# A change to a kernel

A Trainium2 kernel in Tile. Each change is traced through the code before it is run; then its result is given, and at the end why.

## The inputs

From the reference program:

~~~python
D_MODEL = 1024
BATCH = 1
SEQ = 2048
DEPTH = 1
DEC_BATCH = 8
DEC_SEQ = 1
PAST_LEN = 2048
PAGE_SIZE = 128
N_HEADS = 8
N_KV_HEADS = 2
HEAD_DIM = 64
GROUP = N_HEADS // N_KV_HEADS
ATTN_W = N_HEADS * HEAD_DIM
KV_W = N_KV_HEADS * HEAD_DIM
CONV_CH = D_MODEL - ATTN_W
MIX_W = ATTN_W + CONV_CH
IN_W = ATTN_W + 2 * KV_W + 2 * CONV_CH
CONV_WIDTH = 31
WINDOW = 128
BLOCK = 128
N_BUCKETS = 32
MAX_DISTANCE = WINDOW
N_META = 16
D_FF = 4 * D_MODEL
EPS = 1e-6
kernel_name = "hymba_swa_sink_conformer_conv_decoder_step"
_drawn_inputs = setup_inputs
def setup_inputs(seed: int = 0) -> dict:
    key = jax.random.key(seed)
    ks = jax.random.split(key, 20)
    f = jnp.float32
    nrm = lambda k, shape, sc: jax.random.normal(k, shape, f) * sc
    return {
        'x_prompt': nrm(ks[0], (BATCH, SEQ, D_MODEL), 1.0),
        'x_sample': nrm(ks[1], (DEC_BATCH, DEC_SEQ, D_MODEL), 1.0),
        'cache_k': nrm(ks[2], (DEPTH, DEC_BATCH, WINDOW, N_KV_HEADS, HEAD_DIM), 1.0),
        'cache_v': nrm(ks[3], (DEPTH, DEC_BATCH, WINDOW, N_KV_HEADS, HEAD_DIM), 1.0),
        'state_conv': nrm(ks[4], (DEPTH, DEC_BATCH, CONV_WIDTH - 1, CONV_CH), 0.5),
        'meta_tokens': nrm(ks[5], (N_META, D_MODEL), 1.0),
        'rel_bias': nrm(ks[6], (N_BUCKETS, N_HEADS), 0.5),
        'norm1_g': 1.0 + nrm(ks[7], (DEPTH, D_MODEL), 0.02),
        'w_in': nrm(ks[8], (DEPTH, D_MODEL, IN_W), D_MODEL ** -0.5),
        'attn_sinks': nrm(ks[9], (DEPTH, N_HEADS), 0.5),
        'conv_w': nrm(ks[10], (DEPTH, CONV_WIDTH, CONV_CH), CONV_WIDTH ** -0.5),
        'conv_b': nrm(ks[11], (DEPTH, CONV_CH), 0.02),
        'conv_ln_g': 1.0 + nrm(ks[12], (DEPTH, CONV_CH), 0.02),
        'conv_ln_b': nrm(ks[13], (DEPTH, CONV_CH), 0.02),
        'w_out': nrm(ks[14], (DEPTH, MIX_W, D_MODEL), MIX_W ** -0.5),
        'norm2_g': 1.0 + nrm(ks[15], (DEPTH, D_MODEL), 0.02),
        'w_up': nrm(ks[16], (DEPTH, D_MODEL, D_FF), D_MODEL ** -0.5),
        'w_down': nrm(ks[17], (DEPTH, D_FF, D_MODEL), D_FF ** -0.5),
        'norm_f_g': 1.0 + nrm(ks[18], (D_MODEL,), 0.02),
    }
def setup_inputs(seed=0):
    import zlib
    import numpy as np
    out = dict(_drawn_inputs(seed))
    spreads = {}
    factors = {'norm1_g': 2.726,
     'attn_sinks': 23.185,
     'conv_b': 3.195,
     'conv_ln_g': 15.09,
     'conv_ln_b': 39.698,
     'norm2_g': 9.615,
     'norm_f_g': 25.254}
    for name, (base, spread) in spreads.items():
        noise = np.random.default_rng([zlib.crc32(name.encode()), seed]).standard_normal(out[name].shape)
        drawn = base * np.exp(spread * noise) if base else spread * noise
        out[name] = __import__('jax').numpy.asarray(drawn.astype(out[name].dtype))
    for name, factor in factors.items():
        out[name] = (out[name] * factor).astype(out[name].dtype)
    return out
~~~

## The kernel

This version passes the check below.

~~~python
from contextlib import ExitStack
import concourse.bass as bass
import concourse.tile as tile
from concourse import mybir
from concourse.masks import make_identity
F32 = mybir.dt.float32
F32R = mybir.dt.float32r
AF = mybir.ActivationFunctionType
ALU = mybir.AluOpType
PSUM = bass.MemoryType.PSUM
D = 1024
SEQ = 2048
NMETA = 16
NSMP = 8
HD = 64
NH = 8
WIN = 128
CW = 31
EPS = 1e-6
NEG = -1.0e30
PT = [384, 448, 448, 448, 320]
BQ = [128, 112, 112, 112, 80]
NT = len(PT)
RT = [PT[i] + (NSMP if i == NT - 1 else 0) for i in range(NT)]
TI = [RT[i] + (NMETA if i == 0 else 0) for i in range(NT)]
OFF = [TI[i] - RT[i] for i in range(NT)]
XO = [8 * sum(TI[:i]) for i in range(NT)]
YO = [8 * sum(RT[:i]) for i in range(NT)]
TM = max(TI)
TS = max(TM, CW - 1 + TI[0])
EW = 384
S_IN, S_OUT, S_FF = 0, 14, 22
NSLAB_W = 86
G1, G2, GF, CWT, CB, LG, LB, SK, SKR = 0, 8, 16, 24, 148, 152, 156, 160, 168
NSMALL = 169
HR = [slice(0, HD), slice(HD, 2 * HD)]
STEP = "step"
class Background:
    def __init__(self, clock):
        self.clock = clock
        self.gens = []
    def add(self, gen, first=False):
        if first:
            self.gens.insert(0, gen)
        else:
            self.gens.append(gen)
        return gen
    def step(self, budget):
        t0 = self.clock[0]
        for g in list(self.gens):
            while True:
                if self.clock[0] - t0 >= budget:
                    return
                try:
                    r = next(g)
                except StopIteration:
                    self.gens.remove(g)
                    break
                if r is STEP:
                    break
    def drain(self, gens=None):
        while any(g in self.gens for g in gens) if gens is not None else self.gens:
            self.step(DRAIN)
def trunk(tc, x_in, w_all, smalls, rel, ck, cv, sconv, y_out, kv_out, ck_out, cv_out, up_out, us_out):
    nc = tc.nc
    with ExitStack() as ctx:
        cp = ctx.enter_context(tc.tile_pool(name="cp", bufs=1))
        tp = ctx.enter_context(tc.tile_pool(name="tp", bufs=NSLOT))
        tm = ctx.enter_context(tc.tile_pool(name="tm", bufs=NTMP))
        sl = ctx.enter_context(tc.tile_pool(name="sl", bufs=3))
        at = ctx.enter_context(tc.tile_pool(name="at", bufs=1))
        dr = ctx.enter_context(tc.tile_pool(name="dr", bufs=1, space=bass.MemoryType.DRAM))
        pm = ctx.enter_context(tc.tile_pool(name="pm", bufs=3, space=PSUM))
        pa = ctx.enter_context(tc.tile_pool(name="pa", bufs=2, space=PSUM))
        p1 = ctx.enter_context(tc.tile_pool(name="p1", bufs=1, space=PSUM))
        clock = [0.0]
        def dcost(ap, extra=0.0):
            n = 1
            for s in ap.shape[1:]:
                n *= s
            clock[0] += n / 960.0 + 0.07 + extra
        def tt(out, a, b, op):
            dcost(out)
            return nc.vector.tensor_tensor(out, a, b, op=op)
        def stt(out, a, s, b, op0, op1):
            dcost(out, 0.06)
            return nc.vector.scalar_tensor_tensor(out, a, s, b, op0=op0, op1=op1)
        def ts(out, a, s1, s2, op0, op1=None):
            dcost(out)
            if op1 is None:
                return nc.vector.tensor_scalar(out, a, s1, None, op0=op0)
            return nc.vector.tensor_scalar(out, a, s1, s2, op0=op0, op1=op1)
        def recip(out, a):
            dcost(out)
            clock[0] += out.shape[-1] * 0.0054
            return nc.vector.reciprocal(out, a)
        def act(out, a, f, bias=0.0, scale=1.0, accum_out=None):
            if accum_out is None:
                return nc.scalar.activation(out, a, f, bias=bias, scale=scale)
            return nc.scalar.activation(out, a, f, bias=bias, scale=scale, accum_out=accum_out)
        def cpy(out, a):
            return nc.scalar.copy(out, a)
        def f(ap):
            return ap.bitcast(F32)
        def slot(dt=F32):
            t = tp.tile([128, TS], dt, tag="t", name="t")
            return t
        def tmp(dt=F32):
            t = tm.tile([128, TM], dt, tag="m", name="m")
            return t
        def misc():
            t = p1.tile([128, 512], F32, tag="st", name="st")
            return t
        def mm(out, lhsT, rhs, start, stop):
            return nc.tensor.matmul(out, lhsT, rhs, start=start, stop=stop)
        sm = cp.tile([128, NSMALL], F32, name="sm")
        nc.sync.dma_start(sm, smalls)
        relt = tp.tile([128, TM], F32, tag="t", name="relt")
        nc.sync.dma_start(relt[:33, :8 + EW], rel)
        idn = cp.tile([128, 128], F32, name="idn")
        make_identity(nc, idn)
        one = tmp()
        nc.vector.memset(one[:, :128], 1.0)
        ones = cp.tile([128, 128], F32R, name="ones")
        nc.vector.tensor_copy(ones, one[:, :128])
        epst = cp.tile([128, 1], F32, name="epst")
        nc.vector.memset(epst, EPS)
        sq0 = cp.tile([128, 1], F32, name="sq0")
        act(sq0, epst, AF.Sqrt)
        bias = cp.tile([128, NH, 256], F32, name="bias")
        scr = dr.tile([128, NH, EW], F32, name="scr")
        slabs = []
        nslab_total = NT * NSLAB_W
        order = []
        native = set()
        pos = {"dma": 0, "split": 0}
        raws = {}
        split = {}
        def dma_slab():
            k = pos["dma"]
            if k >= len(order):
                return
            if k in native:
                tag = ("raw", "whi", "wlo")[k % 3]
                r = sl.tile([128, 8, 128], F32, tag=tag, name="wnat", bufs=NRAW if tag == "raw" else NSPL)
            else:
                r = sl.tile([128, 8, 128], F32, tag="raw", name="raw", bufs=NRAW)
            nc.sync.dma_start(r, w_all[order[k]].rearrange("p (k m) -> p k m", k=8))
            raws[k] = r
            pos["dma"] += 1
        def split_slab():
            k = pos["split"]
            if k >= len(order):
                return
            while pos["dma"] <= k:
                dma_slab()
            if k in native:
                split[k] = (raws.pop(k), None)
                pos["split"] += 1
                return
            r = raws.pop(k)
            hi = sl.tile([128, 8, 128], F32R, tag="whi", name="whi", bufs=NSPL)
            lo = sl.tile([128, 8, 128], F32R, tag="wlo", name="wlo", bufs=NSPL)
            cpy(hi, r)
            tt(lo, r, f(hi), ALU.subtract)
            split[k] = (hi, lo)
            pos["split"] += 1
        pend = []
        def flush():
            while pend:
                pend.pop(0)()
        bg = Background(clock)
        cur = [0]
        def pe_step(hi, lo, n, evac, budget, late=False, parts=1):
            k = cur[0]
            cur[0] += 1
            while pos["split"] <= min(k + LA, len(order) - 1):
                split_slab()
            while pos["dma"] < min(k + LA + 1 + NRAW, len(order)):
                dma_slab()
            flush_now = late
            if flush_now:
                flush()
            wh, wl = split.pop(k)
            ps = pm.tile([128, 512], F32, tag="mm", name="mm")
            o = ps[:, :n]
            seq = []
            if lo is None:
                seq = [(wh, hi, c) for c in range(8)]
            elif late:
                for c in range(8):
                    seq += [(wh, hi, c), (wh, lo, c), (wl, hi, c)]
            else:
                for c in range(8):
                    seq += [(wh, hi, c), (wh, lo, c)]
                seq += [(wl, hi, c) for c in range(8)]
            cut = [len(seq) * (p + 1) // parts for p in range(parts)]
            for j, (w, a, c) in enumerate(seq):
                mm(o, w[:, c, :], a[c], j == 0, j == len(seq) - 1)
                if j + 1 == cut[0]:
                    old = list(pend)
                    pend.clear()
                    for e in old:
                        e()
                if j + 1 in cut:
                    bg.step(budget / parts)
            pend.append(lambda: evac(ps))
        def colsum(a, n):
            hi = tmp(F32R)
            lo = tmp(F32R)
            cpy(hi[:, :n], a[:, :n])
            tt(lo[:, :n], a[:, :n], f(hi[:, :n]), ALU.subtract)
            ps = misc()
            mm(ps[:, :n], ones, hi[:, :n], True, False)
            mm(ps[:, :n], ones, lo[:, :n], False, True)
            return ps
        def norm_stats(chunks, n, ready=None):
            ssum = None
            prev = None
            for c in range(8):
                while ready is not None and not ready(c):
                    yield STEP
                sq = tmp()
                act(sq[:, :n], chunks[c][:, :n], AF.Square)
                yield
                if c == 0:
                    prev = sq
                elif c == 1:
                    ssum = tm.tile([128, TM], F32, tag="ss", name="ss", bufs=2)
                    tt(ssum[:, :n], prev[:, :n], sq[:, :n], ALU.add)
                else:
                    tt(ssum[:, :n], ssum[:, :n], sq[:, :n], ALU.add)
                yield
            ps = colsum(ssum, n)
            yield STEP
            rt = tmp()
            act(rt[:, :n], ps[:, :n], AF.Sqrt, bias=epst, scale=1.0 / D)
            rs = tm.tile([128, TM], F32, tag="rs", name="rs", bufs=2)
            recip(rs[:, :n], rt[:, :n])
            yield rs
        def run_stats(gen, box):
            for r in gen:
                if r is None or r is STEP:
                    yield r
                else:
                    box.append(r)
        def norm_split(chunks, n, gcol, hi, lo, ready=None):
            box = []
            yield from run_stats(norm_stats(chunks, n, ready), box)
            rs = box[0]
            prev = None
            if lo is None:
                for c in range(8):
                    h = slot()
                    stt(h[:, :n], chunks[c][:, :n], sm[:, gcol + c:gcol + c + 1], rs[:, :n], ALU.mult, ALU.mult)
                    hi.append(h)
                    yield
                return
            def fin(p):
                c, h = p
                tt(lo[c][:, :n], h[:, :n], f(hi[c][:, :n]), ALU.subtract)
            for c in range(8):
                h = tmp()
                stt(h[:, :n], chunks[c][:, :n], sm[:, gcol + c:gcol + c + 1], rs[:, :n], ALU.mult, ALU.mult)
                hi.append(slot(F32R))
                lo.append(slot(F32R))
                cpy(hi[c][:, :n], h[:, :n])
                yield
                if prev is not None:
                    fin(prev)
                    yield
                prev = (c, h)
            fin(prev)
        st = [dict() for _ in range(NT)]
        def load_x(i):
            ch = []
            for c in range(8):
                t = slot()
                (nc.sync if i == 0 else nc.gpsimd).dma_start(t[:, :TI[i]], x_in[:, XO[i] + c * TI[i]:XO[i] + (c + 1) * TI[i]])
                ch.append(t)
            return ch
        def norm1_gen(i):
            x = load_x(i)
            yield STEP
            st[i]["h1h"], st[i]["h1l"] = [], (None if i < NAT else [])
            yield from norm_split(x, TI[i], G1, st[i]["h1h"], st[i]["h1l"])
        hist = {}
        def win_alloc(i):
            n = TI[i]
            s = st[i]
            if i == 0:
                k0 = slot(F32R)
                k1 = slot(F32R)
                kl = slot(F32R)
                vt = slot()
                s["kh"], s["kl"], s["vt"], s["ko"] = [k0[:, :n], k1[:, :n]], kl[:, :n], vt[:, :n], 0
                s["u"] = []
                for c in range(4):
                    t = slot()
                    nc.vector.memset(t[:, :CW - 1], 0.0)
                    s["u"].append(t[:, :CW - 1 + n])
            else:
                kk = at.tile([128, 3, 128 + TM], F32R, tag="kk", name="kk")
                vt = at.tile([128, 128 + TM], F32, tag="vt", name="vt")
                s["kh"], s["kl"], s["vt"], s["ko"] = [kk[:, 0], kk[:, 1]], kk[:, 2], vt[:, :], 128
                s["kk"] = kk
                u = at.tile([128, 4, CW - 1 + TM], F32, tag="u", name="u")
                s["u"] = [u[:, c, :] for c in range(4)]
            s["q"] = {}
        def win_evac(i, m):
            n = TI[i]
            s = st[i]
            last = i == NT - 1
            if m < 8:
                c = m // 2
                if m % 2 == 0:
                    def ev(ps):
                        sg = tmp()
                        act(sg[:, :n], ps[:, :n], AF.Sigmoid)
                        s["sg"] = sg
                else:
                    def ev(ps):
                        u = s["u"][c]
                        if i > 0:
                            cpy(u[:, :CW - 1], st[i - 1]["uh"][:, c, :])
                        tt(u[:, CW - 1:CW - 1 + n], ps[:, :n], s["sg"][:, :n], ALU.mult)
                        if c == 0:
                            uh = at.tile([128, 4, CW - 1], F32, tag="uh", name="uh", bufs=2)
                            s["uh"] = uh
                        e = CW - 1 + OFF[i] + PT[i]
                        cpy(s["uh"][:, c, :], u[:, e - (CW - 1):e])
                        s.setdefault("udone", []).append(c)
                        if c == 3 and last:
                            nc.gpsimd.dma_start(up_out, s["uh"])
            elif m == 8:
                def ev(ps):
                    o = s["ko"]
                    if i > 0:
                        p = st[i - 1]["khist"]
                        cpy(s["kk"][:, :, :128], f(p))
                    for kv in range(2):
                        hr, xr = HR[kv], HR[1 - kv]
                        kh = s["kh"][kv][:, o:o + n]
                        cpy(kh[hr], ps[hr, :n])
                        cpy(kh[xr], ps[hr, :n])
                        tt(s["kl"][hr, o:o + n], ps[hr, :n], f(kh[hr]), ALU.subtract)
                    e = o + OFF[i] + PT[i]
                    if last:
                        e0 = OFF[i] + PT[i]
                        kvo = at.tile([128, 2, 128 + NSMP], F32, tag="kvo", name="kvo")
                        s["kvo"] = kvo
                        cpy(kvo[:, 0, :], ps[:, e0 - 128:e0 + NSMP])
                    else:
                        kn = at.tile([128, 3, 128], F32R, tag="khist", name="khist")
                        if i > 0:
                            cpy(kn, f(s["kk"][:, :, e - 128:e]))
                        else:
                            cpy(kn[:, 0, :], f(s["kh"][0][:, e - 128:e]))
                            cpy(kn[:, 1, :], f(s["kh"][1][:, e - 128:e]))
                            cpy(kn[:, 2, :], f(s["kl"][:, e - 128:e]))
                        s["khist"] = kn
            elif m == 9:
                def ev(ps):
                    o = s["ko"]
                    if i > 0:
                        cpy(s["vt"][:, :128], st[i - 1]["vhist"])
                    cpy(s["vt"][:, o:o + n], ps[:, :n])
                    e = o + OFF[i] + PT[i]
                    if last:
                        cpy(s["kvo"][:, 1, :], s["vt"][:, e - 128:e + NSMP])
                        nc.gpsimd.dma_start(kv_out, s["kvo"])
                    else:
                        vn = at.tile([128, 128], F32, tag="vhist", name="vhist")
                        cpy(vn, s["vt"][:, e - 128:e])
                        s["vhist"] = vn
            else:
                def ev(ps):
                    c = m - 10
                    for kv in range(2):
                        hr, xr = HR[kv], HR[1 - kv]
                        q = slot(F32R)
                        s["q"][kv * 4 + c] = q
                        act(q[hr, :n], ps[hr, :n], AF.Copy, scale=HD ** -0.5)
                        stt(q[xr, :n], ps[hr, :n], HD ** -0.5, f(q[hr, :n]), ALU.mult, ALU.subtract)
                    if last:
                        if c == 0:
                            qs = at.tile([128, NSMP, NH], F32, tag="qs", name="qs")
                            nc.vector.memset(qs, 0.0)
                            s["qs"] = qs
                        e = OFF[i] + PT[i]
                        for kv in range(2):
                            r = HR[kv]
                            act(s["qs"][r, :, kv * 4 + c], ps[r, e:e + NSMP], AF.Copy, scale=HD ** -0.5)
            return ev
        def win_step(i, m, budget):
            n = TI[i]
            s = st[i]
            if m == 0:
                win_alloc(i)
            pe_step([t[:, :n] for t in s["h1h"]], None if i < NAT else [t[:, :n] for t in s["h1l"]], n, win_evac(i, m), budget,
                    parts=PARTS1 if i == 1 else 1)
        def cat_alloc(i):
            ch = at.tile([128, 4, TM], F32R, tag="cah", name="cah")
            cl = at.tile([128, 4, TM], F32R, tag="cal", name="cal")
            st[i]["cah"], st[i]["cal"] = ch, cl
        def attn_gen(i, blocks):
            s = st[i]
            bq = BQ[i]
            for b in blocks:
                q0 = b * bq
                qc = OFF[i] + q0
                kc = s["ko"] + qc
                k0 = max(kc - 128, 0)
                na = kc - k0
                nk = na + bq
                vps = misc()
                nc.tensor.transpose(vps[:na, 0:128], s["vt"][:, k0:kc], idn)
                nc.tensor.transpose(vps[:bq, 128:256], s["vt"][:, kc:kc + bq], idn)
                yield STEP
                vh = at.tile([128, 2, 128], F32R, tag="vh", name="vh", bufs=2)
                vl = at.tile([128, 2, 128], F32R, tag="vl", name="vl", bufs=2)
                for j, r in ((0, na), (1, bq)):
                    cpy(vh[:r, j, :], vps[:r, j * 128:(j + 1) * 128])
                    tt(vl[:r, j, :], vps[:r, j * 128:(j + 1) * 128], f(vh[:r, j, :]), ALU.subtract)
                for kv in range(2):
                    hr = HR[kv]
                    sp = []
                    for c in range(4):
                        if c % 2 == 0:
                            t = pa.tile([128, 2, 256], F32, tag="s", name="s")
                            sp.append(t)
                        o = sp[-1][:bq, c % 2, :nk]
                        q = s["q"][kv * 4 + c]
                        mm(o, q[:, qc:qc + bq], s["kh"][kv][:, k0:k0 + nk], True, False)
                        mm(o, q[hr, qc:qc + bq], s["kl"][hr, k0:k0 + nk], False, True)
                    yield STEP
                    p = at.tile([128, 4, 256], F32, tag="p", name="p", bufs=NPB)
                    mx = at.tile([128, 4], F32, tag="mx", name="mx", bufs=2)
                    nm = at.tile([128, 4], F32, tag="nm", name="nm", bufs=2)
                    es = at.tile([128, 4], F32, tag="es", name="es", bufs=2)
                    dn = at.tile([128, 4], F32, tag="dn", name="dn", bufs=2)
                    rd = at.tile([128, 4], F32, tag="rd", name="rd", bufs=2)
                    b0 = 128 - na
                    for c in range(4):
                        h = kv * 4 + c
                        dcost(p[:, c, :nk], 0.06)
                        nc.vector.tensor_tensor_reduce(
                            out=p[:bq, c, :nk], in0=sp[c // 2][:bq, c % 2, :nk], in1=bias[:bq, h, b0:b0 + nk],
                            scale=1.0, scalar=sm[:bq, SK + h:SK + h + 1], op0=ALU.add, op1=ALU.max,
                            accum_out=mx[:bq, c:c + 1])
                    ts(nm[:bq], mx[:bq], -1.0, None, ALU.mult)
                    tt(es[:bq], sm[:bq, SK + kv * 4:SK + kv * 4 + 4], mx[:bq], ALU.subtract)
                    act(es[:bq], es[:bq], AF.Exp)
                    for c in range(4):
                        act(p[:bq, c, :nk], p[:bq, c, :nk], AF.Exp, bias=nm[:bq, c:c + 1], accum_out=dn[:bq, c:c + 1])
                    yield STEP
                    tt(dn[:bq], dn[:bq], es[:bq], ALU.add)
                    recip(rd[:bq], dn[:bq])
                    for c in range(4):
                        act(p[:bq, c, :nk], p[:bq, c, :nk], AF.Copy, scale=rd[:bq, c:c + 1])
                    yield STEP
                    pp = []
                    for j, (a, r) in enumerate(((0, na), (na, bq))):
                        t = pa.tile([128, 512], F32, tag="pt", name="pt")
                        for c in range(4):
                            nc.tensor.transpose(t[:r, c * bq:(c + 1) * bq], p[:bq, c, a:a + r], idn[:bq, :bq])
                        pp.append(t)
                    yield STEP
                    pts = []
                    for j, r in ((0, na), (1, bq)):
                        ph = at.tile([128, 512], F32R, tag=f"ph{j}", name=f"ph{j}")
                        pl = at.tile([128, 512], F32R, tag=f"pl{j}", name=f"pl{j}")
                        cpy(ph[:r, :4 * bq], pp[j][:r, :4 * bq])
                        pts.append((ph, pl, r))
                    for j, r in ((0, na), (1, bq)):
                        tt(pts[j][1][:r, :4 * bq], pp[j][:r, :4 * bq], f(pts[j][0][:r, :4 * bq]), ALU.subtract)
                    yield STEP
                    ot = misc()
                    o = ot[:, :4 * bq]
                    for j, (ph, pl, r) in enumerate(pts):
                        mm(o, vh[:r, j, :], ph[:r, :4 * bq], j == 0, False)
                        mm(o, vh[:r, j, :], pl[:r, :4 * bq], False, False)
                        mm(o, vl[:r, j, :], ph[:r, :4 * bq], False, j == 1)
                    yield STEP
                    ov = ot[hr, :4 * bq].rearrange("p (c q) -> p c q", c=4)
                    ch = s["cah"][hr, :, q0:q0 + bq]
                    cpy(ch, ov)
                    tt(s["cal"][hr, :, q0:q0 + bq], ov, f(ch), ALU.subtract)
                    yield
                s["adone"] = s.get("adone", 0) + 1
        def sample_gen(i):
            s = st[i]
            e = OFF[i] + PT[i]
            qs = s["qs"]
            kvo = s["kvo"]
            nq = NSMP * NH
            sbias = at.tile([nq, 129], F32, tag="sbias", name="sbias")
            a = scr[:]
            nc.gpsimd.dma_start(sbias, bass.AP(tensor=a.tensor, offset=a.offset + 127, ap=[[EW, nq], [1, 129]]))
            scs = misc()
            def cache(src, b):
                t = at.tile([128, 128], F32, tag="ckb", name="ckb", bufs=2)
                nc.gpsimd.dma_start(t, src[:, b * 128:(b + 1) * 128])
                return t
            kbs = [cache(ck, 0), cache(ck, 1)]
            for b in range(NSMP):
                yield STEP
                kb = kbs.pop(0)
                if 0 < b < NSMP - 1:
                    kbs.append(cache(ck, b + 1))
                mm(scs[:, b * NH:(b + 1) * NH], kb, qs[:, b, :], True, True)
                yield
            yield STEP
            sct = at.tile([128, nq], F32, tag="sct", name="sct")
            cpy(sct, scs[:, :nq])
            yield STEP
            ps = misc()
            nc.tensor.transpose(ps[:nq, :128], sct, idn)
            yield STEP
            srow = at.tile([nq, 129], F32, tag="srow", name="srow")
            cpy(srow[:, :128], ps[:nq, :128])
            yield STEP
            ps = misc()
            mm(ps[:nq, :NSMP], qs.rearrange("p b h -> p (b h)"), kvo[:, 0, 128:128 + NSMP], True, True)
            yield STEP
            dm = at.tile([nq, NSMP], F32, tag="dm", name="dm")
            nc.gpsimd.memset(dm, 1.0)
            nc.gpsimd.affine_select(out=dm, in_=dm, pattern=[[-NH, NSMP]], compare_op=ALU.is_ge, fill=0.0,
                                    base=0, channel_multiplier=1)
            nc.gpsimd.affine_select(out=dm, in_=dm, pattern=[[NH, NSMP]], compare_op=ALU.is_ge, fill=0.0,
                                    base=NH - 1, channel_multiplier=-1)
            yield STEP
            sself = at.tile([nq, NSMP], F32, tag="sself", name="sself")
            tt(sself, ps[:nq, :NSMP], dm, ALU.mult)
            nc.vector.tensor_reduce(srow[:, 128:129], sself, op=ALU.add, axis=mybir.AxisListType.X)
            mx = at.tile([nq, 4], F32, tag="smx", name="smx")
            tt(srow, srow, sbias, ALU.add)
            nc.vector.tensor_reduce(mx[:, 0:1], srow, op=ALU.max, axis=mybir.AxisListType.X)
            tt(mx[:, 0:1], mx[:, 0:1], sm[:nq, SKR:SKR + 1], ALU.max)
            ts(mx[:, 1:2], mx[:, 0:1], -1.0, None, ALU.mult)
            yield
            act(mx[:, 2:3], sm[:nq, SKR:SKR + 1], AF.Exp, bias=mx[:, 1:2])
            act(srow, srow, AF.Exp, bias=mx[:, 1:2], accum_out=mx[:, 3:4])
            yield STEP
            tt(mx[:, 3:4], mx[:, 3:4], mx[:, 2:3], ALU.add)
            recip(mx[:, 3:4], mx[:, 3:4])
            ts(srow, srow, mx[:, 3:4], None, ALU.mult)
            ts(sself, dm, srow[:, 128:129], None, ALU.mult)
            yield STEP
            ps = misc()
            nc.tensor.transpose(ps[:, 0:nq], srow[:, :128], idn[:nq, :nq])
            nc.tensor.transpose(ps[:NSMP, nq:2 * nq], sself, idn[:nq, :nq])
            nc.tensor.transpose(ps[:NSMP, 2 * nq:2 * nq + 128], kvo[:, 1, 128:128 + NSMP], idn)
            yield STEP
            pT = at.tile([128, nq], F32, tag="spT", name="spT")
            pS = at.tile([NSMP, nq + 128], F32, tag="spS", name="spS")
            cpy(pT, ps[:, 0:nq])
            cpy(pS, ps[:NSMP, nq:2 * nq + 128])
            yield STEP
            po = misc()
            vbs = [cache(cv, 0), cache(cv, 1)]
            for b in range(NSMP):
                yield STEP
                vb = vbs.pop(0)
                if 0 < b < NSMP - 1:
                    vbs.append(cache(cv, b + 1))
                mm(po[:, b * NH:(b + 1) * NH], vb, pT[:, b * NH:(b + 1) * NH], True, True)
                yield
            mm(po[:, nq:2 * nq], pS[:, nq:nq + 128], pS[:, 0:nq], True, True)
            yield STEP
            oc = at.tile([128, nq], F32, tag="soc", name="soc")
            cpy(oc, po[:, 0:nq])
            tt(oc, po[:, nq:2 * nq], oc, ALU.add)
            yield
            for kv in range(2):
                hr = HR[kv]
                ov = oc[hr].rearrange("p (b k c) -> p k c b", b=NSMP, k=2)[:, kv]
                ch = s["cah"][hr, :, e:e + NSMP]
                cpy(ch, ov)
                tt(s["cal"][hr, :, e:e + NSMP], ov, f(ch), ALU.subtract)
            yield
        def conv_gen(i):
            s = st[i]
            n = PT[i]
            r = RT[i]
            o = OFF[i]
            cvs = s["cvs"] = {}
            for c in range(4):
                if i == 0 and c in CPE:
                    continue
                while len(s.get("udone", [])) <= c:
                    yield STEP
                a = slot()
                u = s["u"][c]
                wc = CWT + c * CW
                ts(a[:, :n], u[:, o:o + n], sm[:, wc:wc + 1], sm[:, CB + c:CB + c + 1], ALU.mult, ALU.add)
                yield
                for k in range(1, CW):
                    stt(a[:, :n], u[:, o + k:o + k + n], sm[:, wc + k:wc + k + 1], a[:, :n], ALU.mult, ALU.add)
                    yield
                if i == NT - 1:
                    sct = tmp()
                    sc = sct[:, :NSMP * CW].rearrange("p (b k) -> p b k", b=NSMP)
                    nc.gpsimd.dma_start(sc[:, :, :CW - 1], sconv[:, c])
                    cpy(sc[:, :, CW - 1], u[:, CW - 1 + o + n:CW - 1 + o + n + NSMP])
                    nc.gpsimd.dma_start(us_out[:, c], sc)
                    prt = tmp()
                    pr = prt[:, :NSMP * CW].rearrange("p (b k) -> p b k", b=NSMP)
                    wv = sm[:, wc:wc + CW].unsqueeze(1).broadcast_to([128, NSMP, CW])
                    tt(pr, sc, wv, ALU.mult)
                    nc.vector.tensor_reduce(a[:, n:r], pr, op=ALU.add, axis=mybir.AxisListType.X)
                    ts(a[:, n:r], a[:, n:r], sm[:, CB + c:CB + c + 1], None, ALU.add)
                    yield
                cvs[c] = a
            while len(cvs) < 4:
                yield STEP
            su = tmp()
            tt(su[:, :r], cvs[0][:, :r], cvs[1][:, :r], ALU.add)
            yield
            tt(su[:, :r], su[:, :r], cvs[2][:, :r], ALU.add)
            yield
            tt(su[:, :r], su[:, :r], cvs[3][:, :r], ALU.add)
            yield STEP
            ps = colsum(su, r)
            yield STEP
            for c in range(4):
                stt(cvs[c][:, :r], ps[:, :r], -1.0 / 512, cvs[c][:, :r], ALU.mult, ALU.add)
                yield
            ssum = tm.tile([128, TM], F32, tag="ss", name="ss", bufs=2)
            prev = None
            for c in range(4):
                sq = tmp()
                act(sq[:, :r], cvs[c][:, :r], AF.Square)
                if c == 0:
                    prev = sq
                elif c == 1:
                    tt(ssum[:, :r], prev[:, :r], sq[:, :r], ALU.add)
                else:
                    tt(ssum[:, :r], ssum[:, :r], sq[:, :r], ALU.add)
                yield
            yield STEP
            ps = colsum(ssum, r)
            yield STEP
            rt = tmp()
            act(rt[:, :r], ps[:, :r], AF.Sqrt, bias=epst, scale=1.0 / 512)
            rs = tm.tile([128, TM], F32, tag="rs", name="rs", bufs=2)
            recip(rs[:, :r], rt[:, :r])
            yield
            s["cvh"], s["cvl"] = [], []
            zs = []
            for c in range(4):
                t = cvs[c]
                tt(t[:, :r], t[:, :r], rs[:, :r], ALU.mult)
                yield
            for c in range(4):
                t = cvs[c]
                z = tmp()
                sg = tmp()
                ts(z[:, :r], t[:, :r], sm[:, LG + c:LG + c + 1], sm[:, LB + c:LB + c + 1], ALU.mult, ALU.add)
                act(sg[:, :r], z[:, :r], AF.Sigmoid)
                tt(t[:, :r], z[:, :r], sg[:, :r], ALU.mult)
                yield
            while s.get("adone", 0) < PT[i] // BQ[i]:
                yield STEP
            for c in range(4):
                t = cvs[c]
                hi = slot(F32R)
                lo = slot(F32R)
                cpy(hi[:, :r], t[:, :r])
                s["cvh"].append(hi)
                s["cvl"].append(lo)
                yield
            for c in range(4):
                tt(s["cvl"][c][:, :r], cvs[c][:, :r], f(s["cvh"][c][:, :r]), ALU.subtract)
                yield
        def conv_pe_gen(i):
            s = st[i]
            n = RT[i]
            o = OFF[i]
            while "cvs" not in s:
                yield STEP
            for c in CPE:
                while len(s.get("udone", [])) <= c:
                    yield STEP
                u = s["u"][c]
                ps = pm.tile([128, 512], F32, tag="mm", name="cps")
                for k in range(CW):
                    j = CWT + c * CW + k
                    dg = slot()
                    act(dg[:, :128], idn, AF.Copy, scale=sm[:, j:j + 1])
                    mm(ps[:, :n], dg[:, :128], u[:, o + k:o + k + n], k == 0, k == CW - 1)
                    if k % PEK == PEK - 1:
                        yield STEP
                yield STEP
                a = slot()
                act(a[:, :n], ps[:, :n], AF.Identity, bias=sm[:, CB + c:CB + c + 1])
                s["cvs"][c] = a
                yield STEP
        def wout_step(i, m, budget):
            s = st[i]
            n = RT[i]
            hi = [s["cah"][:, c, :n] for c in range(4)] + [t[:, :n] for t in s["cvh"]]
            lo = [s["cal"][:, c, :n] for c in range(4)] + [t[:, :n] for t in s["cvl"]]
            if m == 0:
                s["x2"] = []
            xr = slot()
            c0 = XO[i] + m * TI[i] + OFF[i]
            nc.gpsimd.dma_start(xr[:, :n], x_in[:, c0:c0 + n])
            def ev(ps):
                tt(xr[:, :n], ps[:, :n], xr[:, :n], ALU.add)
                s["x2"].append(xr)
            pe_step(hi, lo, n, ev, budget)
        def norm2_gen(i):
            s = st[i]
            s["h2h"], s["h2l"] = [], []
            while "x2" not in s:
                yield STEP
            yield from norm_split(s["x2"], RT[i], G2, s["h2h"], s["h2l"], ready=lambda c: len(s["x2"]) > c)
        def up_step(i, fc, budget):
            s = st[i]
            n = RT[i]
            if fc % 8 == 0:
                s["hh"], s["hl"] = [], []
            def ev(ps):
                r = tmp()
                act(r[:, :n], ps[:, :n], AF.Relu)
                h = tmp()
                act(h[:, :n], r[:, :n], AF.Square)
                hh = slot(F32R)
                hl = slot(F32R)
                cpy(hh[:, :n], h[:, :n])
                tt(hl[:, :n], h[:, :n], f(hh[:, :n]), ALU.subtract)
                s["hh"].append(hh)
                s["hl"].append(hl)
            pe_step([t[:, :n] for t in s["h2h"]], [t[:, :n] for t in s["h2l"]], n, ev, budget)
        def down_step(i, g, d, budget):
            s = st[i]
            n = RT[i]
            def ev(ps):
                y = s["x2"][d]
                tt(y[:, :n], ps[:, :n], y[:, :n], ALU.add)
                if g == 3:
                    s["ydone"] = d + 1
            if d == 0:
                flush()
            pe_step([t[:, :n] for t in s["hh"]], [t[:, :n] for t in s["hl"]], n, ev, budget, late=d == 0)
        def final_gen(i):
            s = st[i]
            n = RT[i]
            s.setdefault("ydone", 0)
            box = []
            yield from run_stats(norm_stats(s["x2"], n, ready=lambda c: s["ydone"] > c), box)
            rs = box[0]
            for c in range(8):
                y = s["x2"][c]
                stt(y[:, :n], y[:, :n], sm[:, GF + c:GF + c + 1], rs[:, :n], ALU.mult, ALU.mult)
                nc.gpsimd.dma_start(y_out[:, YO[i] + c * n:YO[i] + (c + 1) * n], y[:, :n])
                yield
        def bias_gen():
            for h in range(NH):
                ps = misc()
                mm(ps[:, :EW], relt[:33, h:h + 1].broadcast_to([33, 128]), relt[:33, 8:8 + EW], True, True)
                yield STEP
                e = tmp()
                cpy(e[:, :EW], ps[:, :EW])
                nc.gpsimd.dma_start(scr[:, h, :], e[:, :EW])
                yield
            a = scr[:]
            nc.gpsimd.dma_start(bias, bass.AP(tensor=a.tensor, offset=a.offset + 127,
                                              ap=[[NH * EW - 1, 128], [EW, NH], [1, 256]]))
            yield
        def ff_budget(i, up):
            t = 24 * (RT[i] / 2400.0 + 0.0025)
            full = max(0.5, t - 1.2 - RT[i] / 960.0 - 0.2)
            nxt = PT[min(i + 1, NT - 1)]
            return min(full, FB * (0.24 * nxt + 16) / 64)
        ff_order = []
        for g in range(4):
            for c in range(8):
                ff_order.append(("u", g, c))
            for d in range(8):
                ff_order.append(("d", g, d))
        prog = []
        for m in range(14):
            prog.append(("in", 0, m))
        for m in range(8):
            prog.append(("in", 1, m))
        prog.append(("sync_bg",))
        for m in range(8):
            prog.append(("out", 0, m))
        prog.append(("n2", 0))
        for m in range(8, 14):
            prog.append(("in", 1, m))
        prog.append(("sync_n2", 0))
        for i in range(NT):
            last = i == NT - 1
            if not last:
                prog.append(("bg", i + 1))
            cut = 56 if i == NT - 2 else 64
            for k in range(cut):
                if k == 56 and i + 2 < NT:
                    prog.append(("n1", i + 2))
                prog.append(("ff", i) + ff_order[k])
            if not last:
                prog.append(("sync_bg",))
                if cut == 64:
                    prog.append(("fin", i))
                    prog.append(("n2", i + 1))
                for m in range(8):
                    prog.append(("out", i + 1, m))
                if cut == 56:
                    prog.append(("n2", i + 1))
                    for k in range(56, 64):
                        prog.append(("ff", i) + ff_order[k])
                    prog.append(("fin", i))
                if i + 2 < NT:
                    prog.append(("sync_n1", i + 2))
                    for m in range(14):
                        prog.append(("in", i + 2, m))
                prog.append(("sync_n2", i + 1))
            else:
                prog.append(("fin", i))
        for op in prog:
            if op[0] == "in":
                if op[1] < NAT:
                    native.add(len(order))
                order.append(S_IN + op[2])
            elif op[0] == "out":
                order.append(S_OUT + op[2])
            elif op[0] == "ff":
                _, i, t, g, k = op
                order.append(S_FF + g * 16 + (k if t == "u" else 8 + k))
        g0 = norm1_gen(0)
        next(g0)
        for _ in range(2):
            dma_slab()
        bg.add(g0)
        bg.drain()
        gens = {}
        cat_alloc(0)
        gens["n1"] = [bg.add(norm1_gen(1)), bg.add(bias_gen())]
        gens["conv"] = [bg.add(conv_gen(0))]
        started0 = False
        for op in prog:
            k = op[0]
            if k == "in":
                _, i, m = op
                if i == 2 and m == 0:
                    nc.gpsimd.dma_start(ck_out, ck)
                    nc.gpsimd.dma_start(cv_out, cv)
                if i == 1 and m == 0:
                    flush()
                    bg.drain(gens["n1"])
                    gens["conv"].append(bg.add(conv_pe_gen(0), True))
                    gens["attn"] = [bg.add(attn_gen(0, range(j, PT[0] // BQ[0], NS0)), True) for j in reversed(range(NS0))]
                win_step(i, m, 24 * (TI[i] / 2400.0) - 1.2 - 0.6)
            elif k == "out":
                _, i, m = op
                wout_step(i, m, ff_budget(i, False))
            elif k == "ff":
                _, i, t, g, c = op
                b = ff_budget(i, t == "u")
                if t == "u":
                    up_step(i, g * 8 + c, b)
                else:
                    down_step(i, g, c, b)
            elif k == "bg":
                i = op[1]
                flush()
                cat_alloc(i)
                gens["attn"] = [bg.add(attn_gen(i, range(j, PT[i] // BQ[i], NS1))) for j in range(NS1)]
                if i == NT - 1:
                    gens["attn"].append(bg.add(sample_gen(i)))
                gens["conv"] = [bg.add(conv_gen(i))]
            elif k == "sync_bg":
                flush()
                bg.drain(gens["attn"] + gens["conv"])
            elif k == "n1":
                gens["n1"] = [bg.add(norm1_gen(op[1]))]
            elif k == "sync_n1":
                bg.drain(gens["n1"])
            elif k == "n2":
                gens["n2"] = [bg.add(norm2_gen(op[1]))]
            elif k == "sync_n2":
                flush()
                bg.drain(gens["n2"])
            elif k == "fin":
                gens["fin"] = [bg.add(final_gen(op[1]))]
                if op[1] == NT - 1:
                    flush()
                    bg.drain()
NSLOT = 52
NTMP = 5
NRAW = 2
NSPL = 3
LA = 2
DRAIN = 1.5
FB = 1.3
NAT = 0
NS0 = 2
NS1 = 1
NPB = 2
PEK = 8
PARTS1 = 3
CPE = [3]
def _pack(inp):
    import numpy as np
    A = lambda n: np.asarray(inp[n], dtype=np.float32)
    xp, xs, meta = A("x_prompt")[0], A("x_sample")[:, 0], A("meta_tokens")
    cols = []
    p = 0
    for i in range(NT):
        parts = [xp[p:p + PT[i]]]
        if i == 0:
            parts.insert(0, meta)
        if i == NT - 1:
            parts.append(xs)
        t = np.concatenate(parts, 0)
        cols.append(t.T.reshape(8, 128, -1).transpose(1, 0, 2).reshape(128, -1))
        p += PT[i]
    x_in = np.concatenate(cols, 1)
    def slab(w):
        n = w.shape[1] // 128
        return w.reshape(8, 128, n, 128).transpose(2, 1, 0, 3).reshape(n, 128, 1024)
    heads = np.array([[c * 64 + np.arange(64), (c + 4) * 64 + np.arange(64)] for c in range(4)]).reshape(-1)
    w = A("w_in")[0]
    a0, b0 = 768, 1280
    order = []
    for c in range(4):
        order += [b0 + c * 128 + np.arange(128), a0 + c * 128 + np.arange(128)]
    order += [512 + np.arange(128), 640 + np.arange(128), heads]
    w_in = w[:, np.concatenate(order)]
    w_out = A("w_out")[0][np.concatenate([heads, 512 + np.arange(512)])]
    sl = [slab(w_in), slab(w_out)]
    up, dn = slab(A("w_up")[0]), A("w_down")[0]
    for g in range(4):
        sl += [up[g * 8:(g + 1) * 8], slab(dn[g * 1024:(g + 1) * 1024])]
    w_all = np.concatenate(sl, 0)
    fm = lambda v: v.reshape(-1, 128).T
    cw = A("conv_w")[0]
    sinks = A("attn_sinks")[0]
    skr = np.zeros((128, 1), np.float32)
    skr[:64, 0] = np.broadcast_to(sinks[None], (8, 8)).reshape(-1)
    smalls = np.concatenate([
        fm(A("norm1_g")[0]), fm(A("norm2_g")[0]), fm(A("norm_f_g")),
        cw.reshape(CW, 4, 128).transpose(2, 1, 0).reshape(128, -1),
        fm(A("conv_b")[0]), fm(A("conv_ln_g")[0]), fm(A("conv_ln_b")[0]),
        np.broadcast_to(sinks[None], (128, 8)), skr], 1)
    dist = 255 - np.arange(EW)
    dd = np.clip(dist, 0, 128)
    large = 16 + (np.log(np.maximum(dd, 1).astype(np.float32) / np.float32(16)) / np.float32(np.log(8.0))
                  * np.float32(16)).astype(np.int32)
    bucket = np.where(dd < 16, dd, np.minimum(large, 31))
    ok = (dist >= 0) & (dist <= 128)
    oh = np.zeros((33, EW), np.float32)
    oh[bucket[ok], np.nonzero(ok)[0]] = 1.0
    oh[32, ~ok] = NEG
    rel = np.concatenate([np.concatenate([A("rel_bias"), np.ones((1, 8), np.float32)], 0), oh], 1)
    ck = A("cache_k")[0].transpose(2, 3, 0, 1).reshape(128, 8 * 128)
    cv = A("cache_v")[0].transpose(1, 0, 2, 3).reshape(128, 8 * 128)
    sc = A("state_conv")[0].transpose(2, 0, 1).reshape(4, 128, 8, CW - 1).transpose(1, 0, 2, 3)
    return dict(x_in=x_in, w_all=w_all, smalls=smalls, rel=rel, ck=ck, cv=cv, sconv=sc)
_OUTS = [
    ("y_out", (128, 8 * sum(RT))), ("kv_out", (128, 2, 128 + NSMP)), ("ck_out", (128, 1024)),
    ("cv_out", (128, 1024)), ("up_out", (128, 4, CW - 1)), ("us_out", (128, 4, NSMP, CW)),
]
def build(shapes):
    import concourse.bacc as bacc
    nc = bacc.Bacc("TRN2", target_bir_lowering=False, num_devices=1)
    args = [nc.dram_tensor(n, s, F32, kind="ExternalInput").ap() for n, s in shapes.items()]
    args += [nc.dram_tensor(n, s, F32, kind="ExternalOutput").ap() for n, s in _OUTS]
    with tile.TileContext(nc) as tc:
        trunk(tc, *args)
    return nc
def kernel(**inputs):
    import numpy as np
    from concourse.bass_utils import run_bass_kernel_spmd
    arrays = {k: np.ascontiguousarray(v) for k, v in _pack(inputs).items()}
    nc = build({k: v.shape for k, v in arrays.items()})
    r = run_bass_kernel_spmd(nc, [arrays], core_ids=[0]).results[0]
    y = r["y_out"]
    yt = [y[:, YO[i]:YO[i] + 8 * RT[i]].reshape(128, 8, RT[i]).transpose(2, 1, 0).reshape(RT[i], D) for i in range(NT)]
    yt = np.concatenate(yt, 0)
    y_prompt = np.ascontiguousarray(yt[None, :SEQ])
    y_sample = np.ascontiguousarray(yt[SEQ:, None, :])
    kv = r["kv_out"]
    nkp = np.ascontiguousarray(kv[:, 0, :128].T.reshape(1, 1, 128, 2, HD))
    nvp = np.ascontiguousarray(kv[:, 1, :128].T.reshape(1, 1, 128, 2, HD))
    ncp = np.ascontiguousarray(r["up_out"].transpose(2, 1, 0).reshape(1, 1, CW - 1, 512))
    ko = r["ck_out"].reshape(2, HD, 8, 128).transpose(2, 3, 0, 1)
    vo = r["cv_out"].reshape(128, 8, 2, HD).transpose(1, 0, 2, 3)
    kn = kv[:, 0, 128:].T.reshape(8, 1, 2, HD)
    vn = kv[:, 1, 128:].T.reshape(8, 1, 2, HD)
    nks = np.ascontiguousarray(np.concatenate([ko[:, 1:], kn], 1)[None])
    nvs = np.ascontiguousarray(np.concatenate([vo[:, 1:], vn], 1)[None])
    ncs = np.ascontiguousarray(r["us_out"][..., 1:].transpose(2, 3, 1, 0).reshape(1, 8, CW - 1, 512))
    return y_prompt, y_sample, nkp, nvp, ncp, nks, nvs, ncs
~~~

## The check

Each version is built for the chip and then run in the instruction-level simulator with its race detector on. The run must end, and the outputs must be finite and agree with the reference within bounds. A version can fail by a data race, a semaphore race, a deadlock, NaN or inf, wrong values, a read of memory that it has not written, or a refusal by the build. The simulator fills memory that was never written with NaN and refuses most reads of bytes that still belong to an earlier tile. Tile gives a tile its slot at its first write; tiles of one tag take their slots in the order in which the code first writes them, while other ready work may be reordered; a deadlock over slots is found when the kernel is built.

## Change 1, to the kernel above

~~~diff
--- before.py
+++ after.py
@@ -119,10 +119,11 @@
         nc.sync.dma_start(relt[:33, :8 + EW], rel)
         idn = cp.tile([128, 128], F32, name="idn")
         make_identity(nc, idn)
-        one = tmp()
-        nc.vector.memset(one[:, :128], 1.0)
+        one = slot()
+        ones32 = one[:, :128]
+        nc.vector.memset(ones32, 1.0)
         ones = cp.tile([128, 128], F32R, name="ones")
-        nc.vector.tensor_copy(ones, one[:, :128])
+        nc.vector.tensor_copy(ones, ones32)
         epst = cp.tile([128, 1], F32, name="epst")
         nc.vector.memset(epst, EPS)
         sq0 = cp.tile([128, 1], F32, name="sq0")
@@ -217,6 +218,19 @@
         def norm_stats(chunks, n, ready=None):
             ssum = None
             prev = None
+            if chunks is st[0].get("x"):
+                ps = misc()
+                for c in range(8):
+                    sq = tmp()
+                    act(sq[:, :n], chunks[c][:, :n], AF.Square)
+                    mm(ps[:, :n], ones32, sq[:, :n], c == 0, c == 7)
+                    yield
+                rt = tmp()
+                act(rt[:, :n], ps[:, :n], AF.Sqrt, bias=epst, scale=1.0 / D)
+                rs = tm.tile([128, TM], F32, tag="rs", name="rs", bufs=2)
+                recip(rs[:, :n], rt[:, :n])
+                yield rs
+                return
             for c in range(8):
                 while ready is not None and not ready(c):
                     yield STEP
@@ -276,11 +290,12 @@
             ch = []
             for c in range(8):
                 t = slot()
-                (nc.sync if i == 0 else nc.gpsimd).dma_start(t[:, :TI[i]], x_in[:, XO[i] + c * TI[i]:XO[i] + (c + 1) * TI[i]])
+                q = nc.gpsimd if i > 1 else (nc.sync, nc.scalar)[c % 2] if i == 0 else nc.sync
+                q.dma_start(t[:, :TI[i]], x_in[:, XO[i] + c * TI[i]:XO[i] + (c + 1) * TI[i]])
                 ch.append(t)
             return ch
         def norm1_gen(i):
-            x = load_x(i)
+            x = st[i]["x"] = load_x(i)
             yield STEP
             st[i]["h1h"], st[i]["h1l"] = [], (None if i < NAT else [])
             yield from norm_split(x, TI[i], G1, st[i]["h1h"], st[i]["h1l"])
@@ -832,13 +847,16 @@
                 order.append(S_FF + g * 16 + (k if t == "u" else 8 + k))
         g0 = norm1_gen(0)
         next(g0)
+        g1 = norm1_gen(1)
+        next(g1)
+        bg.add(bias_gen())
         for _ in range(2):
             dma_slab()
         bg.add(g0)
         bg.drain()
         gens = {}
         cat_alloc(0)
-        gens["n1"] = [bg.add(norm1_gen(1)), bg.add(bias_gen())]
+        gens["n1"] = [bg.add(g1)]
         gens["conv"] = [bg.add(conv_gen(0))]
         started0 = False
         for op in prog:
@@ -901,7 +919,7 @@
 NS1 = 1
 NPB = 2
 PEK = 8
-PARTS1 = 3
+PARTS1 = 4
 CPE = [3]
 def _pack(inp):
     import numpy as np
~~~

### Trace

1. The hunks, in order.
 - `one` moves from tag `m` (`NTMP = 5`) to tag `t` (`NSLOT = 52`). `ones32 = one[:, :128]` stays plain F32, and `ones` is still copied from it.
 - `norm_stats` gains a branch for the list `st[0]["x"]`. It takes one `misc()` bank (tag `st`, pool `p1`, one buffer), eight `tmp()` squares, eight fp32 matmuls, then `rt` and `rs`.
 - `load_x` spreads its queues: sync/scalar alternating for i=0, sync for i=1, gpsimd beyond.
 - `norm1_gen` stores the list in `st[i]["x"]`.
 - The start traces `g1` up to its first yield, and adds `bias_gen()` to `bg` ahead of `g0`. `gens["n1"]` then holds `g1` alone.
 - `PARTS1` goes from 3 to 4.

2. `one` in tag `t`. It is written by `nc.vector.memset(ones32, 1.0)` before the copy to `ones` and before any matmul of the branch. Its last readers are tile 0's eight matmuls, all traced during the first drain. Tag `t` holds by then `relt`, `one`, 8 chunks of x0 and 8 of x1, which is 18. Tile 0's `hi` and `lo` add 16, giving 34 of 52. No pressure arises here.

3. Does the branch fire only for tile 0? `chunks is st[0].get("x")` compares identity. `norm1_gen(0)` stores its list before `norm_split` is entered. Tile 1's list and each `x2` list are other objects, and `st` is bound before any generator body runs. Only tile 0 takes the branch.

4. Operands of the new matmul: stationary `ones32` is [128,128] F32 in SBUF, moving `sq[:, :400]` is F32 in SBUF, and the output is 400 fp32 = 1600 bytes, inside one 2 KiB bank. `c == 0` starts the group and `c == 7` closes it. Tile 0 has n = `TI[0]` = 384 + 16 = 400. The instruction is legal, and its sum over partitions is the same quantity that the split `colsum` formed.

5. Queues: `nc.scalar.dma_start` is an HWDGE issue, which the Trainium skill lists for the ACT queue. Each chunk is a separate tile, so the loads do not overlap, and the reader of each chunk is an ordinary dependence.

6. `PARTS1 = 4`: with `NAT = 0` the sequence has 24 matmuls, so `cut` is [6, 12, 18, 24]. The evacuation of old work occurs at j+1 = 6, and `bg.step` runs four times at a quarter of the budget. The last cut is 24, so the group still completes. The traced order shifts slightly; nothing is lost.

7. Now the order of the first drain. `bg.gens` is [bias_gen, g0], because `bg.add(bias_gen())` precedes `bg.add(g0)`. `bg.drain()` calls `step(1.5)`.
 - `bias_gen`, head 0: `ps = misc()`, named B0 here, is written by `mm(ps[:, :EW], ...)`. Then comes `yield STEP`, which breaks to the next generator. B0's only reader, `cpy(e[:, :EW], ps[:, :EW])`, is not yet traced.
 - `g0` resumes after its own `yield STEP` and enters the branch. `ps = misc()`, named N0, is first written by the c=0 matmul. N0 is thus the second tile of tag `st` in code order.

8. How far does `g0` run before `bias_gen` gets another turn? Its yields in the branch are plain, so `step` stays on it until the clock passes 1.5. The clock advances only through `dcost` and `recip`; `act` and `mm` add nothing. All eight trips therefore run in one go: sq0 ... sq7 in tag `m`, with eight matmuls into N0. Then `rt` takes a ninth `m` tile, and `recip` adds 400/960 + 0.07 + 400·0.0054, about 2.65. The value `rs` is put in the box by `run_stats` without a yield outward, so `norm_split` also takes an `h = tmp()`, the tenth `m` tile, before its yield. Only then does `step` return. The next `step` resumes `bias_gen`, where `e = tmp()` becomes the eleventh `m` tile.

9. Do the slots allow this order? Tag `st` has one buffer and B0 holds it. B0 is released after its accessors, the last being the copy into `e`. Follow the demands:
 - The c=0 matmul needs N0's slot, so it needs B0 released, so it needs the copy into `e`.
 - sq0 to sq4 fill the five `m` slots. The release of sq0 needs the c=0 matmul, its reader. The other four have matmuls that write the same N0, so none of the five can be released either.
 - sq5 must be first written before `e`, as tag `m` is granted in code order. sq5 needs one of the five slots.
 - `e` comes after sq5, sq6, sq7, `rt` and `h`.
 The chain closes: `e` → sq5 → sq0's release → N0 → B0's release → `e`.

10. Could reordering of ready work break the cycle? The copy into `e` may move ahead of other ACT work only once `e` has a slot, and code order in tag `m` places it behind sq5. Nor could `e` find room once sq0 to sq4 hold all five buffers. Could another `m` user free something? `one` was the only earlier `m` tile in the old code, and it has left the tag, so all five are available and all five are taken by the squares.

11. Would the earlier form meet the same trouble? There `bias_gen` also spanned a `STEP` with B0 open, but `colsum` allocated its bank only at the end, after all the squares had been consumed on the vector engine by `ssum`. The bank was read by a single `rt` after a single `STEP`, so few `m` tiles lay between. The new branch ties every square's release to the bank itself, which is the difference.

12. Later places: `gens["n1"]` without `bias_gen` is harmless for order, since the unqualified `bg.drain()` finishes `bias_gen` before attention reads `bias`. Nothing there comes before the blocked c=0 matmul.

13. Weighing: operands, identity test, queues and `PARTS1` close. The slot cycle between tag `st` (one buffer) and tag `m` (five buffers) is fixed by the traced order and does not depend on timing, so it should be met while the kernel is being built. The forecast is a deadlock over slots in the first drain.

Verdict before the run: it deadlocks (chance of passing: 4 in 100).

### Result

The version deadlocked.

~~~text
DeadlockException: Deadlock detected!
Tile st_138 (needed by I-141, InstMatmult from kernel.py::115) is waiting for a slot of tag 'st' (without tag= or offset=, a tile's tag is its name) of pool 'p1' (bufs=1); all of that tag's slots are held by st_136.
Tile m_154 (needed by I-155, InstActivation from kernel.py::99) is waiting for a slot of tag 'm' (without tag= or offset=, a tile's tag is its name) of pool 'tm' (bufs=5); all of that tag's slots are held by m_139, m_142, m_145, m_148, m_151.
Tile ckb_14524 (needed by I-14525, InstDMACopy from kernel.py::518) is waiting for a slot of tag 'ckb' (without tag= or offset=, a tile's tag is its name) of pool 'at' (bufs=2); all of that tag's slots are held by ckb_14398, ckb_14400.
Tile whi_329 (needed by I-331, InstTensorCopy from kernel.py::102) is waiting for a slot of tag 'whi' (without tag= or offset=, a tile's tag is its name) of pool 'sl' (bufs=3); all of that tag's slots are held by whi_268, whi_272, whi_278.
Tile raw_333 (needed by I-334, InstDMACopy from kernel.py::149) is waiting for a slot of tag 'raw' (without tag= or offset=, a tile's tag is its name) of pool 'sl' (bufs=2); all of that tag's slots are held by raw_282, raw_284.
If the tiles on a line above must be live at the same time, raise bufs= for their tag or give some of them another tag.
  line 997, in kernel: nc = build({k: v.shape for k, v in arrays.items()})
  line 990, in build: with tile.TileContext(nc) as tc:
~~~

## Trying a fix

Step 9 found this cycle. `st_136` is its B0 and `st_138` its N0; `m_139`, `m_142`, `m_145`, `m_148`, `m_151` are sq0 to sq4, and `m_154` is sq5. Queuing `g0` ahead of `bias_gen()` makes N0's reader `rt` precede every bias bank, keeping the new branch.

~~~diff
--- before.py
+++ after.py
@@ -850,8 +850,8 @@
         g1 = norm1_gen(1)
         next(g1)
-        bg.add(bias_gen())
         for _ in range(2):
             dma_slab()
         bg.add(g0)
+        bg.add(bias_gen())
         bg.drain()
         gens = {}
~~~

Each `step` starts with `g0`, whose branch yields no `STEP`, so N0 is taken and read by `rt` before `bias_gen` first runs. Each square is then released by its own matmul, and each bias bank by its copy into `e`. Both generators still finish in the first drain. The early x1 tiles leave 34 of 52 slots named there. The remaining risk is a later order shifted by `PARTS1 = 4` or by the earlier bias work, which looks small. Chance of passing: 86 in 100.

The patched version passed the check.

The run confirms that tracing `g0` before `bias_gen` removes the cycle; the patched version was not run on a chip. The patch cures the fault for the check, and gives up only `bias_gen`'s place ahead of `g0`. Dropping the `yield STEP` before `cpy(e[:, :EW], ps[:, :EW])` should by the same reading break the cycle too, but that was not run. `PARTS1 = 4` and the queues were not tested alone.

## Why change 1 failed

Tiles of one tag are first written in code order, a rule that the check states, so a reader that needs a late `m` tile cannot overtake the squares written before it. The original kernel called `bg.add(bias_gen())` only after `g0` had drained, so tile 0's statistics never met an open bias bank.

On a chip. The build stops while the instructions are being ordered, so no program exists and nothing reaches a chip.

The trace in hindsight. The forecast was right, and step 9 decided it. Recounts agree: 18 then 34 of 52 `t` tiles, 400 columns as 1600 bytes, 2.65 for `recip`, and `e` as the eleventh `m` tile. The result settles step 10's question whether reordering could break the cycle: it could not. Step 11 goes too far in calling the branch alone the difference: `bias_gen()` was also moved ahead of `g0`, and the patched version keeps the branch and passes. The closings on queues, operands and `PARTS1` were not run in the simulator with the failing version, though the patched version keeps those lines and passes.

To carry over. When a change accumulates into a single-buffered PSUM tag across a loop of temporaries, check whether another generator holds that tag over a yield and needs a later temporary, of the tag that the loop's temporaries use, to release it. Count the temporaries first written in between against the buffers of the temporaries' tag, and check too whether one of them is computed from the blocked bank, as `rt` is from N0: code order in the tag then closes the cycle however many buffers it has.
